# A change to a kernel

A Trainium2 kernel in Tile. Each change is traced through the code before it is run; then its result is given, and at the end why.

## The inputs

From the reference program:

~~~python
D_MODEL = 2048
BATCH = 1
SEQ = 512
DEPTH = 1
CHUNK = 64
Q_BLOCK = 128
SB_HEADS = 8
SB_HEAD_DIM = 128
D_SB = SB_HEADS * SB_HEAD_DIM
D_CONV = D_MODEL // 2
CONV_WIDTH = 31
D_FF = 4 * D_MODEL
EPS = 1e-6
IN_SPLITS = (D_SB, D_SB, D_SB, D_CONV, D_CONV, D_MODEL, D_MODEL)
D_IN = sum(IN_SPLITS)
kernel_name = "stickbreak_conformer_gated_hybrid"
_drawn_inputs = setup_inputs
def setup_inputs(seed: int = 0) -> dict:
    key = jax.random.key(seed)
    ks = jax.random.split(key, 17)
    L = DEPTH
    nrm = lambda k, shape, fan_in: jax.random.normal(k, shape, jnp.float32) * (fan_in ** -0.5)
    gain = lambda k, shape: 1.0 + 0.02 * jax.random.normal(k, shape, jnp.float32)
    small = lambda k, shape: 0.02 * jax.random.normal(k, shape, jnp.float32)
    return {
        "x": jax.random.normal(ks[0], (BATCH, SEQ, D_MODEL), jnp.float32),
        "g_pre_mix": gain(ks[1], (L, D_MODEL)),
        "w_in": nrm(ks[2], (L, D_MODEL, D_IN), D_MODEL),
        "b_in": small(ks[3], (L, D_IN)),
        "w_dw": nrm(ks[4], (L, CONV_WIDTH, D_CONV), CONV_WIDTH),
        "b_dw": small(ks[5], (L, D_CONV)),
        "g_conv_ln": gain(ks[6], (L, D_CONV)),
        "b_conv_ln": small(ks[7], (L, D_CONV)),
        "w_sb_out": nrm(ks[8], (L, D_SB, D_MODEL), D_SB),
        "w_conv_out": nrm(ks[9], (L, D_CONV, D_MODEL), D_CONV),
        "w_o": nrm(ks[10], (L, D_MODEL, D_MODEL), D_MODEL),
        "g_post_mix": gain(ks[11], (L, D_MODEL)),
        "g_pre_mlp": gain(ks[12], (L, D_MODEL)),
        "w_up": nrm(ks[13], (L, D_MODEL, D_FF), D_MODEL),
        "w_down": nrm(ks[14], (L, D_FF, D_MODEL), D_FF),
        "g_post_mlp": gain(ks[15], (L, D_MODEL)),
    }
def setup_inputs(seed=0):
    import zlib
    import numpy as np
    out = dict(_drawn_inputs(seed))
    spreads = {}
    factors = {'g_pre_mix': 2.985,
     'g_conv_ln': 15.006,
     'b_conv_ln': 15.854,
     'g_post_mix': 10.698,
     'g_pre_mlp': 42.163,
     'g_post_mlp': 55.548,
     'b_in': 4.075,
     'b_dw': 5.563}
    for name, (base, spread) in spreads.items():
        noise = np.random.default_rng([zlib.crc32(name.encode()), seed]).standard_normal(out[name].shape)
        drawn = base * np.exp(spread * noise) if base else spread * noise
        out[name] = __import__('jax').numpy.asarray(drawn.astype(out[name].dtype))
    for name, factor in factors.items():
        out[name] = (out[name] * factor).astype(out[name].dtype)
    return out
~~~

## The kernel

This version passes the check below. Parts that the changes do not touch are left out, as marked.

~~~python
import math
from contextlib import ExitStack
import concourse.bass as bass
import concourse.tile as tile
from concourse import mybir
from concourse._compat import with_exitstack
F32 = mybir.dt.float32
F32R = mybir.dt.float32r
AF = mybir.ActivationFunctionType
ALU = mybir.AluOpType
P = 128
D = 2048
T = 512
KT = D // P
H = 8
DC = 1024
# ... lines 17 to 19 left out
HALF = 8
# ... lines 21 to 33 left out
def block_kernel(ctx: ExitStack, tc: tile.TileContext, xT, xt, w_qkgg, w_v, b_v, par, w_sb, w_cv, w_o, w_up, w_dn, g_post, g_post2, out):
    nc = tc.nc
    V, S, G, PE = nc.vector, nc.scalar, nc.gpsimd, nc.tensor
    cpool = ctx.enter_context(tc.tile_pool(name="cpool", bufs=1))
    wpool = ctx.enter_context(tc.tile_pool(name="wpool", bufs=3))
    spool = ctx.enter_context(tc.tile_pool(name="spool", bufs=32))
    rpool = ctx.enter_context(tc.tile_pool(name="rpool", bufs=18))
    psg = ctx.enter_context(tc.tile_pool(name="psg", bufs=4, space=bass.MemoryType.PSUM))
    psa = ctx.enter_context(tc.tile_pool(name="psa", bufs=4, space=bass.MemoryType.PSUM))
    def wide(name, dt=F32R):
        return spool.tile([P, 2 * T], dt, tag="s", name=name)
    def st2(name, dt=F32R):
        t = wide(name, dt)
        return t[:, :T], t[:, T:]
    def rt(name, dt=F32):
        return rpool.tile([P, T], dt, tag="r", name=name)
    def et(name, dt=F32):
        return rpool.tile([P, T], dt, tag="e", bufs=4, name=name)
    def pg(name):
        return psg.tile([P, T], F32, tag="pg", name=name)
    def pa(name):
        return psa.tile([P, T], F32, tag="pa", name=name)
    def f32(ap):
        return ap.bitcast(F32)
    def split(hi, lo, src):
        S.activation(hi, src, AF.Copy)
        V.tensor_tensor(out=lo, in0=src, in1=f32(hi), op=ALU.subtract)
    def load_w(src, name):
        with tc.high_priority(offset=AHEAD):
            raw = wpool.tile([P, HALF * P], F32, tag="raw", name=f"raw_{name}")
            nc.sync.dma_start(raw, src)
            hi = wpool.tile([P, HALF * P], F32R, tag="whi", name=f"whi_{name}")
            lo = wpool.tile([P, HALF * P], F32R, tag="wlo", name=f"wlo_{name}")
            split(hi, lo, raw)
        return hi, lo
    def mm3(ps, wh, wl, xh, xl, start, stop):
        PE.matmul(ps, lhsT=wh, rhs=xh, start=start, stop=False)
        PE.matmul(ps, lhsT=wh, rhs=xl, start=False, stop=False)
        PE.matmul(ps, lhsT=wl, rhs=xh, start=False, stop=stop)
    def strip(name, halves, X, bank=pg):
        ps = bank(f"ps_{name}")
        n = len(halves) * HALF
        for i, src in enumerate(halves):
            wh, wl = load_w(src, f"{name}_{i}")
            for k in range(HALF):
                kt = i * HALF + k
                cs = slice(k * P, (k + 1) * P)
# ... lines 81 to 87 left out
    def col(name, i=0):
        c = _COLS[name] + i
        return par_sb[:, c:c + 1]
# ... lines 91 to 102 left out
    ident = f32(eye)
    epsc = cpool.tile([P, 1], F32, name="epsc")
    V.memset(epsc, EPS)
    def rsqrt4(name, ps, n):
        w = ps.shape[-1]
        v = cpool.tile([P, w], F32, tag="rsv", bufs=2, name=f"{name}_v")
        r = cpool.tile([P, w], F32, name=f"{name}_r")
        q = cpool.tile([P, w], F32, tag="rsq", bufs=2, name=f"{name}_q")
        last = S.activation(q, ps, AF.Sqrt, scale=1.0 / n, bias=epsc)
        V.tensor_scalar(out=v, in0=ps, scalar1=1.0 / n, scalar2=EPS, op0=ALU.mult, op1=ALU.add)
        V.reciprocal(out=r, in_=q)
        V.tensor_tensor(out=q, in0=r, in1=r, op=ALU.mult)
        V.scalar_tensor_tensor(out=q, in0=q, scalar=-0.5, in1=v, op0=ALU.mult, op1=ALU.mult)
        V.scalar_tensor_tensor(out=r, in0=q, scalar=1.5, in1=r, op0=ALU.add, op1=ALU.mult)
        return r, last
    def spread(dst, c4, name):
        w = c4.shape[-1]
        ps = pa(f"{name}_sp")
# ... lines 121 to 125 left out
    def tokcol(srcs, name):
        w = srcs[0].shape[-1] // P
        ps = pa(f"{name}_tc")
# ... lines 129 to 132 left out
    def rms(dst, srcs, name):
        c4, last = rsqrt4(name, tokcol(srcs, name), D)
# ... lines 135 to 145 left out
    V.tensor_scalar(out=wrm, in0=cst[:, 0:1].to_broadcast([P, T]), scalar1=0.0, scalar2=None, op0=ALU.mult)
    wps = pa("wps")
    for i in range(WARM):
        PE.matmul(wps, lhsT=wrm[:, 0:P], rhs=wrm, start=True, stop=True)
    X = []
# ... lines 151 to 155 left out
        S.activation(xh, xr, AF.Identity, scale=col("g_pre", kt))
        V.scalar_tensor_tensor(out=xl, in0=xr, scalar=col("g_pre", kt), in1=f32(xh), op0=ALU.mult, op1=ALU.subtract)
        accum_sq(ssx, xr, kt, "ssx")
        X.append((xh, xl))
    def load_wv(g, j):
        raw = wpool.tile([P, 2 * T], F32, tag="raw", name=f"raw_v{g}_{j}")
        hi = wpool.tile([P, 2 * T], F32R, tag="whi", name=f"whi_v{g}_{j}")
        lo = wpool.tile([P, 2 * T], F32R, tag="wlo", name=f"wlo_v{g}_{j}")
        parts = (slice(0, T), slice(T, 2 * T)) if g == 0 and j == 0 else (slice(0, 2 * T),)
        for i, cs in enumerate(parts):
# ... lines 166 to 174 left out
    def v_mm(pss, g, j, wh, wl):
        for kk in range(2):
            kt = 2 * j + kk
# ... lines 178 to 193 left out
    for j in range(KT // 2):
        wh, wl = load_wv(0, j)
        v_mm(pss0, 0, j, wh, wl)
    with tc.high_priority(offset=AHEAD):
        rcol, last = rms(rstd1, [ssx], "rms1")
    pss1 = [pa(f"psv1_{t}") for t in range(4)]
    for j in range(KT // 2):
        with tc.high_priority(offset=AHEAD):
            wh, wl = load_wv(1, j)
# ... lines 203 to 206 left out
    O = []
    V.tensor_scalar(out=rstdq, in0=rstd1, scalar1=inv, scalar2=None, op0=ALU.mult)
    bq = cpool.tile([P, H], F32, name="bq")
    V.tensor_scalar(out=bq, in0=par_sb[:, _COLS["b_q"]:_COLS["b_q"] + H], scalar1=inv, scalar2=None, op0=ALU.mult)
    def qk(i, bias, scale, name):
        ps = strip_in(i, X)
        t = et(f"t_{name}")
        V.tensor_tensor(out=t, in0=ps, in1=scale, op=ALU.mult)
        hi, lo = st2(name)
        S.activation(hi, t, AF.Identity, bias=bias)
        V.scalar_tensor_tensor(out=lo, in0=t, scalar=bias, in1=f32(hi), op0=ALU.add, op1=ALU.subtract)
# ... lines 218 to 220 left out
    def attention(h, q, k, vs):
# ... lines 222 to 230 left out
        for b in range(3):
# ... lines 232 to 238 left out
            hi, lo = rt(f"sh{h}_{b}", F32R), rt(f"sl{h}_{b}", F32R)
# ... lines 240 to 246 left out
        for b in range(3):
# ... lines 248 to 260 left out
            V.tensor_tensor(out=z[b][:, :w], in0=z[b][:, :w], in1=sf[b][:, :w], op=ALU.subtract)
            e_ = S.activation(z[b][:, :w], z[b][:, :w], AF.Exp)
            hi, lo = rt(f"ah{h}_{b}", F32R), rt(f"al{h}_{b}", F32R)
            split(hi[:, :w], lo[:, :w], z[b][:, :w])
            ah.append(hi)
            al.append(lo)
        po = pa(f"po{h}")
        for kb in range(4):
            b, c0 = BLK[kb]
            n = T - kb * P
            mm3(po[:, kb * P:], vs[kb][0][:, hd], vs[kb][1][:, hd], ah[b][:, c0:c0 + n], al[b][:, c0:c0 + n], kb == 0, kb == 3)
        oh, ol = st2(f"o{h}")
        split(oh, ol, po)
        O.append((oh, ol))
# ... lines 275 to 277 left out
    for h in range(H):
        vs = vs0 if h < 4 else vs1
        q = qk(h, bq[:, h:h + 1], rstdq, f"q{h}")
        k = qk(8 + h, col("b_k", h), rstd1, f"k{h}")
        with tc.high_priority(offset=2 * AHEAD):
            last_exp = attention(h, q, k, vs)
    def gated(ps, bias, name, t=None):
        t = t or et(f"gt_{name}")
        V.tensor_tensor(out=t, in0=ps, in1=rstd1, op=ALU.mult)
        gated.last = S.activation(t, t, AF.Sigmoid, bias=bias)
        return t
    s1 = cpool.tile([P, T], F32, tag="stat", bufs=4, name="s1")
    s2 = cpool.tile([P, T], F32, tag="stat", bufs=4, name="s2")
    ACC = []
    bg = []
    def conv(c, u, acc):
        V.tensor_scalar(out=acc, in0=u, scalar1=col("w_dw", c * CW + CW - 1), scalar2=col("b_dw", c), op0=ALU.mult, op1=ALU.add)
        for j in range(CW - 1):
            sft = CW - 1 - j
            V.scalar_tensor_tensor(out=acc[:, sft:], in0=u[:, :T - sft], scalar=col("w_dw", c * CW + j), in1=acc[:, sft:], op0=ALU.mult, op1=ALU.add)
            yield
        if c == 0:
            V.tensor_copy(s1, acc)
        else:
            V.tensor_tensor(out=s1, in0=s1, in1=acc, op=ALU.add)
        yield
    def glu(c):
        psx = strip_in(16 + c, X)
        u = rt(f"u{c}")
        V.tensor_tensor(out=u, in0=psx, in1=rstd1, op=ALU.mult)
        psb = strip_in(24 + c, X)
        if c < 2:
            with tc.issue_after(last_exp.ins):
                sg = gated(psb, col("b_b", c), f"glu{c}")
        else:
            sg = gated(psb, col("b_b", c), f"glu{c}")
        V.scalar_tensor_tensor(out=u, in0=u, scalar=col("b_a", c), in1=sg, op0=ALU.add, op1=ALU.mult)
        acc = rt(f"acc{c}")
        ACC.append(acc)
        bg.append(conv(c, u, acc))
    def drain(n):
        while n > 0 and bg:
            try:
                next(bg[0])
                n -= 1
            except StopIteration:
                bg.pop(0)
    for c in range(8):
        glu(c)
        drain(14)
    SW = []
    def swish():
        mu = cpool.tile([P, T], F32, tag="stat", bufs=4, name="mu")
        mu4 = cpool.tile([P, 4], F32, name="mu4")
        V.tensor_scalar(out=mu4, in0=tokcol([s1], "lnm"), scalar1=1.0 / DC, scalar2=None, op0=ALU.mult)
        spread(mu, mu4, "lnm")
        yield
        for c in range(8):
            V.tensor_tensor(out=ACC[c], in0=ACC[c], in1=mu, op=ALU.subtract)
            accum_sq(s2, ACC[c], c, "lnv")
            yield
            yield
        rl4, _ = rsqrt4("lnr", tokcol([s2], "lnv"), DC)
        spread(mu, rl4, "lnr")
        yield
        for c in range(8):
            V.tensor_tensor(out=ACC[c], in0=ACC[c], in1=mu, op=ALU.mult)
            sg = rt(f"lsg{c}")
            S.activation(sg, ACC[c], AF.Sigmoid, scale=col("g_ln", c), bias=col("b_ln", c))
            S.activation(ACC[c], ACC[c], AF.Identity, scale=col("g_ln", c), bias=col("b_ln", c))
            yield
            V.tensor_tensor(out=sg, in0=sg, in1=ACC[c], op=ALU.mult)
            SW.append(sg)
            yield
    bg.append(swish())
    M, MM = [], []
    for e in range(KT):
        ps = strip_in(32 + e, X)
        sg = gated(ps, col("b_gs", e), f"gs{e}")
        po = strip(f"sb{e}", [w_sb[e]], O)
        if e < KT // 2:
            MM.append(wide(f"m{e}", F32))
        m = MM[e % 8][:, (e // 8) * T:(e // 8 + 1) * T]
        V.tensor_tensor(out=m, in0=po, in1=sg, op=ALU.mult)
        M.append(m)
        drain(14)
    drain(1000)
    U = []
    for c in range(8):
        uh, ul = st2(f"u{c}")
        split(uh, ul, SW[c])
        U.append((uh, ul))
    sgs = []
    for e in range(KT):
        ps = strip_in(48 + e, X)
        sgs.append(gated(ps, col("b_gc", e), f"gc{e}", rt(f"sgc{e}")))
    with tc.issue_after(gated.last.ins):
        S.preload_act_table_set("sqrt_and_others")
    HT = T // 2
    KC = 8
# ... lines 378 to 395 stand in the diff
            self.twb = [wide(f"{name}_tw{i}", F32) for i in range(4)]
            self.raw, self.tw, self.t1, self.w = {}, {}, {}, {}
            self.n_load = self.n_tw = self.n_t1 = 0
            self.later = []
            self.loads = []
            for b, m in self.steps:
                L = [("b22", (1, 1), (3, 7)), ("b11", (0, 0), (1, 6)), ("b21", (1, 0), (4, 2))]
# ... lines 403 to 409 stand in the diff
                return self.banks[4 * (b[1] % 2) + o]
            o = (o - 2 * b[1] - b[2]) % 4
            return self.banks[2 * o:2 * o + 2]
        def load_next(self):
            (b, key, m), ij, _ = self.loads[self.n_load]
            self.raw[b, key, m] = wpool.tile([P, 2 * T], F32, tag="raw", name=f"raw_{self.name}{self.n_load}")
            nc.sync.dma_start(self.raw[b, key, m], self.w_src(b, m, *ij))
            self.n_load += 1
        def tw_next(self):
            b, m = self.steps[self.n_tw]
            t = self.tw[b, m] = self.twb[self.n_tw % 4]
            nc.sync.dma_start(t, self.w_src(b, m, 0, 1))
            if b[0] == "u":
                nc.gpsimd.dma_start(t, self.w_src(b, m, 1, 1), accum_op=ALU.add)
            self.n_tw += 1
        def t1_next(self, tile=None):
            b, m = self.steps[self.n_t1]
            t = self.t1[b, m] = tile or self.t1b[0 if (b, m) == (self.end, 3) else self.n_t1 % 2]
            for j, q in ((1, nc.sync), (0, nc.gpsimd)):
                for n in range(2):
                    cs = slice(n * T, (n + 1) * T)
                    q.dma_start(t[n], self.w_src(b, m, 0, j)[:, cs], **({"accum_op": ALU.add} if j == 0 else {}))
            self.n_t1 += 1
# ... lines 433 to 445 stand in the diff
            lo = wpool.tile([P, 2 * T], F32R, tag="wlo", name=f"wlo_{self.name}{self.at[u]}")
            if p == 5:
                for n in range(2):
                    cs = slice(n * T, (n + 1) * T)
                    split(hi[:, cs], lo[:, cs], self.t1[b, m][n])
            else:
# ... lines 452 to 457 stand in the diff
            bk = self.bank(b, p)
            if b[0] == "u":
                for k in range(KC):
                    a = self.forms[b[0], LEFT[p], k]
                    cs = slice(k * P, (k + 1) * P)
                    PE.matmul(bk, lhsT=wh[:, cs], rhs=a, start=part == 1 and k == 0, stop=k == KC - 1, skip_group_check=True)
# ... lines 464 to 470 stand in the diff
                ws, ts_ = slice(k2 * T, (k2 + 1) * T), slice(t * P, (t + 1) * P)
# ... lines 472 to 478 stand in the diff
                    self.load_next()
                    self.tw_next()
                self.t1_next()
                self.tw_next()
                self.t1_next()
                for i in range(-AH, N + 3):
                    for j in ((i + AH + 1,) if i > -AH else (0, 1)):
                        if j < N:
                            self.grow(self.un[j])
                    if 1 <= i <= N:
                        post(i, self.un[i - 1])
                    if i + AH < N:
                        u = self.un[i + AH]
                        self.prep(u)
                        while self.n_load < len(self.loads) and all(self.at[x] + (0 if x[3] in (7, 6, 4) else 1) <= i + AH + 1 for x in self.loads[self.n_load - 3][2]):
                            self.load_next()
                        if u[3] == 5 and self.n_t1 < len(self.steps) and (u[0] != self.end or u[2] == 0):
                            self.t1_next()
                        if u[3] == 4 and self.n_tw < len(self.steps):
                            self.tw_next()
                    for job in [x for x in self.later if x[0] <= i]:
                        self.later.remove(job)
                        job[1]()
                    beside(i)
# ... lines 503 to 508 stand in the diff
        V.tensor_tensor(out=s["s3"], in0=a11, in1=a21, op=ALU.subtract)
        yield
        V.scalar_tensor_tensor(out=s["s2"], in0=s["s1"], scalar=-1.0, in1=a11, op0=ALU.mult, op1=ALU.subtract)
        V.scalar_tensor_tensor(out=s["s4"], in0=a12, scalar=-1.0, in1=s["s2"], op0=ALU.mult, op1=ALU.subtract)
# ... lines 513 to 546 stand in the diff
    dpool = ctx.enter_context(tc.tile_pool(name="dpool", bufs=1, space=bass.MemoryType.DRAM))
# ... lines 548 to 555 stand in the diff
    def square_y(t, n):
# ... lines 557 to 581 stand in the diff
        if b == mo.end and part == 1:
# ... lines 583 to 606 stand in the diff
        for t in range(2):
            c, x, y, z = (t, 2 * e), (t, 2 * e + 1), (2 + t, 2 * e), (2 + t, 2 * e + 1)
            if p == 7:
                S.activation(yt(*z), bk[t], AF.Copy)
                V.tensor_tensor(out=Y[z], in0=Y[z], in1=mo.bank(b, 3)[t], op=ALU.subtract)
            if p == 1:
                if t not in UY:
                    UY[t] = rt(f"uy{t}")
                S.activation(UY[t], bk[t], AF.Copy)
            if p == 6:
                V.tensor_tensor(out=UY[t], in0=UY[t], in1=bk[t], op=ALU.add)
            if p == 5:
                V.tensor_tensor(out=yt(*x), in0=UY[t], in1=bk[t], op=ALU.add)
                V.tensor_tensor(out=Y[z], in0=Y[z], in1=Y[x], op=ALU.add)
            if p == 4:
                V.tensor_tensor(out=yt(*y), in0=UY[t], in1=bk[t], op=ALU.add)
# ... lines 623 to 669 stand in the diff
        spread(rstd2, c4, "rms2")
    NK = NF // (2 * KC)
    NE = D // (2 * T)
    PLAIN = 4
    NQ = NF // 2
    dF = [dpool.tile([P, 7 * HT], F32, name=f"dF{i}") for i in range(NQ)]
    def spill(i, F, sb):
        yield from four_sums(F, {"s3": sb[0][:, :HT], "s4": sb[0][:, HT:], "s1": sb[1][:, :HT], "s2": sb[1][:, HT:]})
        nc.sync.dma_start(dF[i][:, 0:2 * HT], sb[0])
        nc.sync.dma_start(dF[i][:, 2 * HT:4 * HT], sb[1])
        nc.sync.dma_start(dF[i][:, 4 * HT:5 * HT], F[0][:, :HT])
        nc.sync.dma_start(dF[i][:, 5 * HT:7 * HT], F[1])
        yield
    for i in range(PLAIN):
        F = []
        for f in (2 * i, 2 * i + 1):
            ps = psu[f] if f < FIRST else strip(f"up{f}", [w_up[f, 0], w_up[f, 1]], HG, pa if f == 4 else pg)
            r = et(f"fr{f}")
            V.scalar_tensor_tensor(out=r, in0=ps, scalar=0.0, in1=rstd2, op0=ALU.max, op1=ALU.mult)
            F.append(rt(f"f{f}"))
            S.activation(F[-1], r, AF.Square)
        list(spill(i, F, [rt(f"sb{i}_{n}") for n in range(2)]))
    UF = {}
    def both(t, o):
        return t.rearrange("p (h n) -> p h n", h=2)[:, :, o:o + HT]
    for k in range(KC):
        h1, h2 = X1[k], X1[k + KC]
        list(four_sums((h1, h2), {"s2": h1[:, :HT], "s3": h1[:, HT:], "s4": h2[:, :HT], "s1": h2[:, HT:]}))
        hi = wide(f"s23_{k}")
        split(hi[:, :T], hi[:, T:], h1)
        UF["u", "s2", k], UF["u", "s3", k] = both(hi, 0), both(hi, HT)
        if k % 2 == 0:
            pair = wide(f"s4_{k}")
        o = (k % 2) * HT
        split(pair[:, o:o + HT], pair[:, T + o:T + o + HT], h2[:, :HT])
        UF["u", "s4", k] = both(pair, o)
        for name, kt, o in (("a11", k, 0), ("s1", k, HT), ("a12", k + KC, 0), ("a22", k + KC, HT)):
            UF["u", name, k] = both(HT2[kt], o)
    BLK_U = [("u", q) for q in range(PLAIN, NQ)]
    BLK_D = [("d", c, e) for c in range(NK) for e in range(NE)]
    FORM = dict(UF)
# ... lines 711 to 717 stand in the diff
    def after_u(i, u):
        b, _, _, p = u
        bk = {x: bank(b, x) for x in (3, 7, 1, 6)}
        if p == 3:
            UT[b] = (rt(f"uz{b[1]}"), [rt(f"f{2 * b[1] + n}") for n in range(2)], [rt(f"sb{b[1]}_{n}") for n in range(2)])
        uz, F, sb = UT[b]
        U, Z = uz[:, :HT], uz[:, HT:]
        def relu(n, op):
            V.scalar_tensor_tensor(out=F[n], in0=F[n], scalar=0.0, in1=rstd2, op0=op, op1=ALU.mult)
            later.append((i + 2 - n, lambda: S.activation(F[n], F[n], AF.Square)))
        def plus(dst, a, x, sign=ALU.add):
            V.tensor_tensor(out=dst, in0=a, in1=bk[x][:, :HT], op=sign)
            V.tensor_tensor(out=dst, in0=dst, in1=bk[x][:, HT:], op=sign)
        if p == 7:
            S.activation(Z, bk[7][:, :HT], AF.Copy)
            V.tensor_tensor(out=Z, in0=Z, in1=bk[7][:, HT:], op=ALU.add)
            plus(Z, Z, 3, ALU.subtract)
        if p == 6:
            S.activation(U, bk[1][:, :HT], AF.Copy)
            V.tensor_tensor(out=U, in0=U, in1=bk[1][:, HT:], op=ALU.add)
            plus(U, U, 6)
        if p == 5:
            plus(F[1][:, :HT], U, 3)
            V.tensor_tensor(out=F[1][:, HT:], in0=F[1][:, :HT], in1=Z, op=ALU.add)
            relu(1, ALU.min)
        if p == 4:
            plus(F[0][:, HT:], U, 7)
        if p == 2:
            S.activation(F[0][:, :HT], bk[1][:, :HT], AF.Copy)
            V.tensor_tensor(out=F[0][:, :HT], in0=F[0][:, :HT], in1=bk[1][:, HT:], op=ALU.add)
            relu(0, ALU.max)
            steps = spill(b[1], F, sb)
            later.append((i + 3, lambda: next(steps)))
            later.append((i + 4, lambda: [next(steps) for _ in range(2)]))
    def form_load(c, step, k, raw):
        c0, w = {1: (0, 2 * HT), 2: (3 * HT, 2 * HT), 3: (5 * HT, 2 * HT), 4: (2 * HT, HT)}[step]
        for n in range(2 * HT // w):
            row = dF[c * KC + (k if step < 4 else 2 * k + n)]
            nc.sync.dma_start(raw[:, n * w:(n + 1) * w], row[:, c0:c0 + w])
        return c, step, k, raw
    def form_split(job):
        c, step, k, raw = job
        names = {1: ("s3", "s4"), 2: ("s2", "a11"), 3: ("a12", "a22"), 4: ("s1", "s1")}[step]
        hi, lo = st2(f"ft{c}_{step}_{k}")
        split(hi, lo, raw)
        for n, name in enumerate(names):
            FORM["d", name, k if step < 4 else 2 * k + n] = halves((hi, lo), n * HT)
    ACC = {}
    def acc(name, e, t):
        if (name, e, t) not in ACC:
            ACC[name, e, t] = rt(f"acc_{name}{e}{t}") if len(ACC) < 18 else cpool.tile([P, T], F32, tag="stat", bufs=4, name=f"acc_{name}{e}{t}")
        return ACC[name, e, t]
    def add(dst, src, sign=ALU.add, first=False):
        if first:
            S.activation(dst, src, AF.Copy)
        else:
            V.tensor_tensor(out=dst, in0=dst, in1=src, op=sign)
    ssp = cpool.tile([P, 16], F32, name="ssp")
    LATE, JUNK, done = {}, [], set()
    def square(t, n, src):
        S.activation(JUNK[0], src, AF.Square, accum_out=ssp[:, 4 * t + n:4 * t + n + 1])
    def half(key, n):
        return LATE[key, n // 2][n % 2]
    def gain(src, t, n):
        V.tensor_tensor(out=src, in0=src, in1=half("g", n), op=ALU.mult)
        done.add((t, n))
    def late_loads(jobs):
        for key, n2 in jobs:
            LATE[key, n2] = st2(f"late_{key}_{n2}", F32)
            for n in (2 * n2, 2 * n2 + 1):
                cs = slice(n * T, (n + 1) * T)
                nc.sync.dma_start(half(key, n), g_post2[cs].partition_broadcast(P) if key == "g" else x1T[key][:, cs])
    def finish(t):
        ss = cpool.tile([P, 1], F32, name=f"ss3_{t}")
        V.tensor_reduce(out=ss, in_=ssp[:, 4 * t:4 * t + 4], op=ALU.add, axis=mybir.AxisListType.X)
        r, _ = rsqrt4(f"rms3{t}", ss, D)
        rn = cpool.tile([P, 1], F32, name=f"rn3_{t}")
        V.tensor_scalar(out=rn, in0=r, scalar1=-1.0, scalar2=None, op0=ALU.mult)
        for n in (0, 1, 3, 2):
            a = ACC[("cx" if t < 2 else "yz")[n % 2], n // 2, t % 2]
            if (t, n) in done:
                V.scalar_tensor_tensor(out=a, in0=a, scalar=(r, rn)[n % 2], in1=half(t, n), op0=ALU.mult, op1=ALU.add)
            else:
                V.scalar_tensor_tensor(out=a, in0=a, scalar=(r, rn)[n % 2], in1=half("g", n), op0=ALU.mult, op1=ALU.mult)
                V.tensor_tensor(out=a, in0=a, in1=half(t, n), op=ALU.add)
            nc.sync.dma_start(out[t * P:(t + 1) * P, n * T:(n + 1) * T], a)
    def after_d(i, u):
        b, part, m, p = u
        _, c, e = b
        first, last = c == 0, c == NK - 1
        if b == END and part == 1:
            if p == 6:
                if m == 0:
                    JUNK.append(STG[0])
# ... lines 812 to 818 left out
        bk = bank(b, p)
# ... lines 820 to 827 left out
        A = {name: [acc(name, e, t) for t in range(2)] for name in {7: "z", 1: "u", 6: "uxyz" if last else "u", 5: "xz" if last else "x", 4: "y", 2: "c"}.get(p, "")}
        for t in range(2):
            if p == 7:
                add(A["z"][t], bk[t], first=first)
                add(A["z"][t], bank(b, 3)[t], ALU.subtract)
# ... lines 833 to 866 left out
    def post(i, u):
# ... lines 868 to 870 left out
    def beside(i):
# ... lines 872 to 876 left out
        while pend_load and pend_load[0][0] <= i and len(pend_split) < (5 if len(pend_load[0][2]) > 1 else len(STG)):
            _, c, job = pend_load.pop(0)
            big = wide(f"fraw{i}", F32) if len(job) > 1 else None
            for n, (step, k) in enumerate(job):
                if big is None:
                    raw = STG[state["form"] % len(STG)]
                    state["form"] += 1
                else:
                    raw = big[:, n * T:(n + 1) * T]
                pend_split.append((max(i + WAIT, DOWN - 5), form_load(c, step, k, raw)))
    def ending(i, u):
        b, part, m, p = u
# ... lines 889 to 924 left out
        "w_up": strips(np.asarray(w_up)[0]),
# ... lines 926 to 936 left out
~~~

## The check

Each version is built for the chip and then run in the instruction-level simulator with its race detector on. The run must end, and the outputs must be finite and agree with the reference within bounds. A version can fail by a data race, a semaphore race, a deadlock, NaN or inf, wrong values, a read of memory that it has not written, or a refusal by the build. The simulator fills memory that was never written with NaN and refuses most reads of bytes that still belong to an earlier tile. Tile gives a tile its slot at its first write; tiles of one tag take their slots in the order in which the code first writes them, while other ready work may be reordered; a deadlock over slots is found when the kernel is built.

## Change 1, to the kernel above

~~~diff
--- before.py
+++ after.py
@@ -378,18 +378,18 @@
     AH = 2
     LEFT = {1: "a11", 2: "a12", 3: "s4", 4: "a22", 5: "s1", 6: "s2", 7: "s3"}
     FIRSTS = (3, 7, 1, 6)
-    def units(b, end=False):
+    def units(b, end=None):
         if b[0] == "u":
             return [(b, 1 if p in FIRSTS else 2, 0, p) for p in (3, 7, 1, 6, 5, 4, 2)]
         one = [(b, 1, m, p) for m in range(4) for p in FIRSTS]
         if end:
-            return one + [(b, 2, m, p) for m in range(4) for p in (5, 4)] + [(b, 2, t, 2) for t in range(2)]
+            return one + [(b, 2, m, p) for m in range(4) for p in (5, 4)] + [(b, 2, n, 2) for n in range(2 if end == "rows" else 4)]
         return one + [(b, 2, m, p) for m in range(4) for p in (5, 4, 2)]
     class Machine:
-        def __init__(self, name, blocks, w_src, forms, t1b):
+        def __init__(self, name, blocks, w_src, forms, t1b, last):
             self.name, self.w_src, self.forms, self.t1b = name, w_src, forms, t1b
-            self.end = blocks[-1]
-            self.un = [u for b in blocks for u in units(b, b == self.end)]
+            self.end, self.rows = blocks[-1], last == "rows"
+            self.un = [u for b in blocks for u in units(b, last if b == self.end else None)]
             self.at = {u: i for i, u in enumerate(self.un)}
             self.steps = [(b, m) for b in blocks for m in range(1 if b[0] == "u" else 4)]
             self.banks = [pa(f"{name}_bk{i}") for i in range(4)] + [pg(f"{name}_bk{i}") for i in range(4, 8)]
@@ -403,7 +403,8 @@
                 for key, ij, ps in L if b[0] == "u" else L[:2]:
                     self.loads.append(((b, key, m), ij, [(b, 1 if p in FIRSTS else 2, m, p) for p in ps]))
                 if b[0] != "u" and m == 3:
-                    self.loads += [((b, "b21", n), (1, 0), [(b, 2, n, p) for p in ((4,) if b == self.end else (4, 2))]) for n in range(4)]
+                    ps = (4, 2) if b != self.end else (4,) if self.rows else (2,)
+                    self.loads += [((b, "b21", n), (1, 0), [(b, 2, n, p) for p in ps]) for n in range(4)]
         def bank(self, b, p):
             o = {3: 0, 5: 0, 7: 1, 4: 1, 1: 2, 2: 2, 6: 3}[p]
             if b[0] == "u":
@@ -433,13 +434,15 @@
         def grow(self, u):
             b, _, m, p = u
             by = {7: "b22", 6: "b11", 4: "b21"}.get(p)
+            if (b, p) == (self.end, 4) and not self.rows:
+                return
             if by and (b[0], p) != ("u", 7):
                 V.tensor_tensor(out=self.tw[b, m], in0=self.tw[b, m], in1=self.raw[b, by, m], op=ALU.add)
         def prep(self, u):
             b, _, m, p = u
-            if (b, p) == (self.end, 2):
+            if (b, p) == (self.end, 2) and self.rows:
                 return
-            if (b, p) == (self.end, 4):
+            if (b, p) == (self.end, 4) and self.rows:
                 self.w[b, m] = wide(f"whi_{self.name}_end{m}"), wide(f"wlo_{self.name}_end{m}")
                 split(*self.w[b, m], self.raw[b, "b21", m])
             hi = wpool.tile([P, 2 * T], F32R, tag="whi", name=f"whi_{self.name}{self.at[u]}")
@@ -452,6 +455,8 @@
                 key = {3: "b22", 1: "b11", 2: "b21"}.get(p)
                 split(hi, lo, self.raw[b, key, m] if key else self.tw[b, m])
             self.w[u] = (hi, lo)
+            if (b, p) == (self.end, 6) and not self.rows:
+                nc.gpsimd.dma_start(self.tw[b, m], self.w_src(b, m, 1, 0), accum_op=ALU.add)
         def product(self, u):
             b, part, m, p = u
             wh, wl = self.w.pop(u, (None, None))
@@ -464,7 +469,7 @@
                     PE.matmul(bk[:, HT:], lhsT=wl[:, cs], rhs=a[:, 0], start=False, stop=k == KC - 1, skip_group_check=True)
                 return
             todo = [(m, wh, wl, k2, t) for k2 in range(2) for t in range(2)]
-            if (b, p) == (self.end, 2):
+            if (b, p) == (self.end, 2) and self.rows:
                 todo = [(n, *self.w[b, n], k2, m) for n in range(4) for k2 in range(2)]
             for m, wh, wl, k2, t in todo:
                 k = 2 * m + k2
@@ -472,7 +477,7 @@
                 ah, al = self.forms[b[0], LEFT[p], k]
                 for n, (a, w) in enumerate(((ah, wh), (ah, wl), (al, wh))):
                     PE.matmul(bk[t], lhsT=a[:, ts_], rhs=w[:, ws], start=part == 1 and k == 0 and n == 0, stop=k == KC - 1 and n == 2, skip_group_check=True)
-        def run(self, post, beside, ending):
+        def run(self, post, beside, ending, after=None):
             N = len(self.un)
             with tc.manual_schedule():
                 for n in range(3):
@@ -503,6 +508,8 @@
                     if 0 <= i < N:
                         self.product(self.un[i])
                         ending(i, self.un[i])
+                if after:
+                    after()
     def four_sums(h, s):
         a11, a21, a12, a22 = h[0][:, :HT], h[0][:, HT:], h[1][:, :HT], h[1][:, HT:]
         V.tensor_tensor(out=s["s1"], in0=a22, in1=a21, op=ALU.subtract)
@@ -513,34 +520,53 @@
         yield
     def halves(hl, o=0):
         return hl[0][:, o:o + HT], hl[1][:, o:o + HT]
-    MF = {}
+    MF, TWO = {}, {}
+    FEW = 6
+    def merge(e, po):
+        V.tensor_tensor(out=sgs[e], in0=po, in1=sgs[e], op=ALU.mult)
+        V.tensor_tensor(out=M[e], in0=M[e], in1=sgs[e], op=ALU.add)
+    def left_forms(k):
+        h1, h2 = M[k], M[k + KC]
+        pair = st2(f"ma2_{k}")
+        MF["o", "a12", k], MF["o", "a22", k] = halves(pair), halves(pair, HT)
+        split(*pair, h2)
+        yield
+        sums = four_sums((h1, h2), {"s2": h1[:, :HT], "s3": h1[:, HT:], "s4": h2[:, :HT], "s1": h2[:, HT:]})
+        next(sums)
+        yield
+        pair = st2(f"ma1_{k}")
+        MF["o", "a11", k], MF["o", "s3", k] = halves(pair), halves(pair, HT)
+        split(*pair, h1)
+        yield
+        next(sums)
+        yield
+        if k % 2 == 0:
+            TWO[k // 2] = st2(f"ms2_{k}")
+        MF["o", "s2", k] = halves(TWO[k // 2], (k % 2) * HT)
+        split(*MF["o", "s2", k], h1[:, :HT])
+        pair = st2(f"ms4_{k}") if k < 4 else (rt(f"ms4h_{k}", F32R), rt(f"ms4l_{k}", F32R))
+        MF["o", "s4", k], MF["o", "s1", k] = halves(pair), halves(pair, HT)
+        split(*pair, h2)
+        yield
+    still = []
     for k in range(KC):
         for e in (k, k + KC):
             po = strip(f"cv{e}", [w_cv[e]], U)
-            V.tensor_tensor(out=sgs[e], in0=po, in1=sgs[e], op=ALU.mult)
-            V.tensor_tensor(out=M[e], in0=M[e], in1=sgs[e], op=ALU.add)
-        h1, h2 = M[k], M[k + KC]
-        pair = st2(f"ma2_{k}")
-        split(*pair, h2)
-        MF["o", "a12", k], MF["o", "a22", k] = halves(pair), halves(pair, HT)
-        sums = four_sums((h1, h2), {"s2": h1[:, :HT], "s3": h1[:, HT:], "s4": h2[:, :HT], "s1": h2[:, HT:]})
-        next(sums)
-        pair = st2(f"ma1_{k}")
-        split(*pair, h1)
-        MF["o", "a11", k], MF["o", "s3", k] = halves(pair), halves(pair, HT)
-        next(sums)
-        if k % 2 == 0:
-            two = st2(f"ms2_{k}")
-        MF["o", "s2", k] = halves(two, (k % 2) * HT)
-        split(*MF["o", "s2", k], h1[:, :HT])
-        pair = st2(f"ms4_{k}")
-        split(*pair, h2)
-        MF["o", "s4", k], MF["o", "s1", k] = halves(pair), halves(pair, HT)
+            if k < KC - 1:
+                merge(e, po)
+            else:
+                still.append((0, lambda e=e, po=po: merge(e, po)))
+        steps = left_forms(k)
+        if k < FEW:
+            list(steps)
+        else:
+            still += [(1 + 5 * (k - FEW) + n, lambda steps=steps: next(steps)) for n in range(5)]
     sy = cpool.tile([P, 16], F32, name="sy")
     sx = cpool.tile([P, 16], F32, name="sx")
     four = [et(f"o_e{i}") for i in range(4)]
     stat4 = [cpool.tile([P, T], F32, tag="stat", bufs=4, name=f"o_stat{i}") for i in range(3)]
-    mo = Machine("o", [("o", 0, 0), ("o", 0, 1)], lambda b, m, i, j: w_o[b[2], i, j, m], MF, [four[:2], stat4[:2]])
+    mo = Machine("o", [("o", 0, 0), ("o", 0, 1)], lambda b, m, i, j: w_o[b[2], i, j, m], MF, [four[:2], stat4[:2]], "k")
+    mo.later += still
     GY, junk = four[2:], stat4[2]
     Y, UY, XT = {}, {}, {}
     gained = set()
@@ -548,8 +574,14 @@
     x1T = [dpool.tile([P, D], F32, name=f"x1T{t}") for t in range(4)]
     def yt(t, n):
         if (t, n) not in Y:
-            Y[t, n] = rt(f"y{t}_{n}")
+            if n > 1 and (t // 2, n) != (1, 2):
+                if (t // 2, n) not in YS:
+                    YS[t // 2, n] = st2(f"y{t}_{n}", F32)
+                Y[t, n] = YS[t // 2, n][t % 2]
+            else:
+                Y[t, n] = rt(f"y{t}_{n}")
         return Y[t, n]
+    YS = {}
     def gy_load(e):
         for n in range(2):
             nc.sync.dma_start(GY[n], g_post[(2 * e + n) * T:(2 * e + n + 1) * T].partition_broadcast(P))
@@ -557,25 +589,28 @@
         S.activation(junk, Y[t, n], AF.Square, accum_out=sy[:, 4 * t + n:4 * t + n + 1])
     def gain_y(t, n):
         V.tensor_tensor(out=Y[t, n], in0=Y[t, n], in1=GY[n % 2], op=ALU.mult)
-        gained.add((t, n))
-    def rownorm(name, sums, t):
-        ss = cpool.tile([P, 1], F32, name=f"{name}_ss{t}")
-        V.tensor_reduce(out=ss, in_=sums[:, 4 * t:4 * t + 4], op=ALU.add, axis=mybir.AxisListType.X)
-        r, _ = rsqrt4(f"{name}{t}", ss, D)
-        rn = cpool.tile([P, 1], F32, name=f"{name}_rn{t}")
+    def rownorm(t):
+        ss = cpool.tile([P, 2], F32, name=f"rmsy_ss{t}")
+        V.tensor_reduce(out=ss, in_=sy[:, 4 * t:4 * t + 8].rearrange("p (t n) -> p t n", t=2), op=ALU.add, axis=mybir.AxisListType.X)
+        r, _ = rsqrt4(f"rmsy{t}", ss, D)
+        rn = cpool.tile([P, 2], F32, name=f"rmsy_rn{t}")
         V.tensor_scalar(out=rn, in0=r, scalar1=-1.0, scalar2=None, op0=ALU.mult)
         return r, rn
-    def row_x1(t):
-        rr = rownorm("rmsy", sy, t)
-        for n in (0, 1, 3, 2):
-            y = Y[t, n]
-            if (t, n) in gained:
-                V.scalar_tensor_tensor(out=y, in0=y, scalar=rr[n % 2], in1=XT[t, n // 2][n % 2], op0=ALU.mult, op1=ALU.add)
-            else:
-                V.scalar_tensor_tensor(out=y, in0=y, scalar=rr[n % 2], in1=GY[n % 2], op0=ALU.mult, op1=ALU.mult)
-                V.tensor_tensor(out=y, in0=y, in1=XT[t, n // 2][n % 2], op=ALU.add)
-            S.activation(junk, y, AF.Square, accum_out=sx[:, 4 * t + n:4 * t + n + 1])
-            nc.sync.dma_start(x1T[t][:, n * T:(n + 1) * T], y)
+    def add_x(t, n, rr):
+        V.scalar_tensor_tensor(out=Y[t, n], in0=Y[t, n], scalar=rr[n % 2][:, t % 2:t % 2 + 1], in1=XT[t, n // 2][n % 2], op0=ALU.mult, op1=ALU.add)
+        nc.sync.dma_start(x1T[t][:, n * T:(n + 1) * T], Y[t, n])
+    FIRST = 2
+    WUP = [[], []]
+    raws = {}
+    def w_first(n):
+        f, i = divmod(n, 2)
+        if n not in raws:
+            raws[n] = wide(f"raw_up{f}_{i}", F32)
+            nc.sync.dma_start(raws[n], w_up[f, i])
+            return
+        hi, lo = wide(f"hi_up{f}_{i}"), wide(f"lo_up{f}_{i}")
+        split(hi, lo, raws[n])
+        WUP[f] += [(hi, lo, slice(k * P, (k + 1) * P)) for k in range(HALF)]
     def post_o(i, u):
         b, part, m, p = u
         e = b[2]
@@ -583,24 +618,26 @@
             if p == 6:
                 if m == 0:
                     mo.t1_next(st2("o_t1x", F32))
-                for t, n2 in [[(2, 0), (2, 1)], [(3, 0), (3, 1), (0, 0)], [(0, 1), (1, 0), (1, 1)], []][m]:
-                    XT[t, n2] = st2(f"xt{t}_{n2}", F32)
-                    for n in range(2):
-                        nc.sync.dma_start(XT[t, n2][n], xt[t * P:(t + 1) * P, (2 * n2 + n) * T:(2 * n2 + n + 1) * T])
                 if m == 3:
                     gy_load(1)
+            if p == 1 and m < 3:
+                w_first(m)
             if m > 0:
                 t = FIRSTS.index(p)
+                if p == 6:
+                    w_first(m - 1)
                 for n in range(2):
                     if m == 1:
                         square_y(t, n)
-                    if m == 2:
+                    if m == 2 + n:
                         gain_y(t, n)
-        if (b, p) == (mo.end, 2):
-            S.activation(yt(m, 2), mo.bank(b, p)[m], AF.Copy)
-            square_y(m, 2)
-            row_x1(m)
-            return
+        if b == mo.end and part == 2:
+            for t, n2 in {(0, 5): [(2, 0)], (0, 4): [(2, 1)], (1, 5): [(3, 0)], (1, 4): [(3, 1)], (2, 5): [(0, 0)], (2, 4): [(1, 0)], (3, 5): [(0, 1)], (3, 4): [(1, 1)]}.get((m, p), ()):
+                XT[t, n2] = st2(f"xt{t}_{n2}", F32)
+                for n in range(2):
+                    nc.sync.dma_start(XT[t, n2][n], xt[t * P:(t + 1) * P, (2 * n2 + n) * T:(2 * n2 + n + 1) * T])
+            if p == 5 and m < 2:
+                w_first(3)
         if m < 3:
             return
         bk = mo.bank(b, p)
@@ -623,47 +660,76 @@
             if p == 2:
                 S.activation(yt(*c), bk[t], AF.Copy)
             if b == mo.end:
-                for tn in {5: (x, z), 4: (y,)}.get(p, ()):
+                for tn in {5: (z, x), 4: (y,), 2: (c,)}.get(p, ()):
                     square_y(*tn)
-                    gain_y(*tn)
-        if (b, p) == (mo.end, 4):
-            row_x1(2)
-            row_x1(3)
+        if b == mo.end and p == 5:
+            for t in (2, 3):
+                gain_y(t, 3)
+        if b == mo.end and p == 4:
+            for t in (2, 3):
+                gain_y(t, 2)
+            rr = rownorm(2)
+            for n in range(4):
+                for t in (2, 3):
+                    add_x(t, n, rr)
+            for t in range(2):
+                gain_y(t, 3)
+    HG, HT2, X1, psu = [], [], [], []
+    def border():
+        psu.extend(pg(f"ps_up{f}") for f in range(FIRST))
+        for kt in range(KT):
+            HT2.append(wide(f"h{kt}"))
+            HG.append((HT2[-1][:, :T], HT2[-1][:, T:]))
+            X1.append(et(f"h1_{kt}") if kt in (2, 3) else rt(f"h1_{kt}"))
+        for h in (1, 0):
+            hs = slice(h * HT, (h + 1) * HT)
+            ps = {}
+            work = []
+            if h == 1:
+                rr = []
+                work.append(lambda: rr.extend(rownorm(0)))
+                for n in (0, 1, 3, 2):
+                    for t in range(2):
+                        if n == 2:
+                            work.append(lambda t=t: gain_y(t, 2))
+                        work.append(lambda t=t, n=n: add_x(t, n, rr))
+            def turn(j):
+                ps[j] = pa(f"xt{h}_{j}")
+                for n in range(2):
+                    kt = 2 * j + n
+                    for t in range(2):
+                        o = n * HT + t * P
+                        PE.transpose(ps[j][:, o:o + P], Y[2 * h + t, kt // 4][:, (kt % 4) * P:(kt % 4 + 1) * P], ident)
+            def parts(j):
+                src = [(2 * j + n, ps[j][:, n * HT:(n + 1) * HT]) for n in range(2)]
+                for kt, a in src:
+                    S.activation(HG[kt][0][:, hs], a, AF.Identity, scale=col("g_pre2", kt))
+                    V.scalar_tensor_tensor(out=HG[kt][1][:, hs], in0=a, scalar=col("g_pre2", kt), in1=f32(HG[kt][0][:, hs]), op0=ALU.mult, op1=ALU.subtract)
+                for kt, a in src:
+                    S.activation(X1[kt][:, hs], a, AF.Identity, scale=col("g_pre2", kt))
+            turn(0)
+            parts(0)
+            turn(1)
+            for j in range(KT // 2):
+                if j + 1 < KT // 2:
+                    parts(j + 1)
+                if j + 2 < KT // 2:
+                    turn(j + 2)
+                for kt in (2 * j, 2 * j + 1):
+                    for _ in range(1):
+                        if work:
+                            work.pop(0)()
+                    for f in range(FIRST):
+                        wh, wl, cs = WUP[f][kt]
+                        mm3(psu[f][:, hs], wh[:, cs], wl[:, cs], HG[kt][0][:, hs], HG[kt][1][:, hs], kt == 0, kt == KT - 1)
+            assert not work
+        for t in (2, 3, 0, 1):
+            for n in range(4):
+                S.activation(junk, Y[t, n], AF.Square, accum_out=sx[:, 4 * t + n:4 * t + n + 1])
     gy_load(0)
-    mo.run(post_o, lambda i: None, lambda i, u: None)
-    def load_s(halves_, name):
-        w = []
-        for i, src in enumerate(halves_):
-            raw = wpool.tile([P, HALF * P], F32, tag="raw", name=f"raw_{name}_{i}")
-            nc.sync.dma_start(raw, src)
-            for j in range(2):
-                hi, lo = st2(f"w_{name}_{i}{j}")
-                split(hi, lo, raw[:, j * T:(j + 1) * T])
-                w += [(hi, lo, slice(k * P, (k + 1) * P)) for k in range(4)]
-        return w
-    FIRST = 2
-    WUP = {0: load_s([w_up[0, 0], w_up[0, 1]], "up0"), 1: []}
-    for i in range(2):
-        wh, wl = load_w(w_up[1, i], f"up1_{i}")
-        WUP[1] += [(wh, wl, slice(k * P, (k + 1) * P)) for k in range(HALF)]
-    psu = [pg(f"ps_up{f}") for f in range(FIRST)]
-    HG, HT2, X1 = [], [], []
-    for kt in range(KT):
-        ps = pa(f"xt{kt}")
-        for t in (2, 3, 0, 1):
-            PE.transpose(ps[:, t * P:(t + 1) * P], Y[t, kt // 4][:, (kt % 4) * P:(kt % 4 + 1) * P], ident)
-        HT2.append(wide(f"h{kt}"))
-        HG.append((HT2[-1][:, :T], HT2[-1][:, T:]))
-        S.activation(HG[kt][0], ps, AF.Identity, scale=col("g_pre2", kt))
-        V.scalar_tensor_tensor(out=HG[kt][1], in0=ps, scalar=col("g_pre2", kt), in1=f32(HG[kt][0]), op0=ALU.mult, op1=ALU.subtract)
-        X1.append(et(f"h1_{kt}") if kt in (2, 3) else rt(f"h1_{kt}"))
-        S.activation(X1[kt], ps, AF.Identity, scale=col("g_pre2", kt))
-        for f in range(FIRST):
-            wh, wl, cs = WUP[f][kt]
-            mm3(psu[f], wh[:, cs], wl[:, cs], HG[kt][0], HG[kt][1], kt == 0, kt == KT - 1)
+    mo.run(post_o, lambda i: None, lambda i, u: None, border)
     ss2 = cpool.tile([P, 4], F32, name="ss2")
-    for t in range(4):
-        V.tensor_reduce(out=ss2[:, t:t + 1], in_=sx[:, 4 * t:4 * t + 4], op=ALU.add, axis=mybir.AxisListType.X)
+    V.tensor_reduce(out=ss2, in_=sx.rearrange("p (t n) -> p t n", t=4), op=ALU.add, axis=mybir.AxisListType.X)
     rstd2 = cpool.tile([P, T], F32, tag="stat", bufs=4, name="rstd2")
     with tc.high_priority(offset=AHEAD):
         c4, _ = rsqrt4("rms2", ss2, D)
@@ -711,7 +777,7 @@
     four = [et(f"mlp_e{i}") for i in range(4)]
     stat2 = [cpool.tile([P, T], F32, tag="stat", bufs=4, name=f"mlp_stat{i}") for i in range(2)]
     STG = four[2:]
-    md = Machine("mlp", BLK_U + BLK_D, lambda b, m, i, j: w_up[2 * b[1] + j, i] if b[0] == "u" else w_dn[b[1], b[2], i, j, m], FORM, [four[:2], stat2])
+    md = Machine("mlp", BLK_U + BLK_D, lambda b, m, i, j: w_up[2 * b[1] + j, i] if b[0] == "u" else w_dn[b[1], b[2], i, j, m], FORM, [four[:2], stat2], "rows")
     DOWN = 7 * len(BLK_U)
     later, bank, END = md.later, md.bank, md.end
     UT = {}
~~~

### Trace

1. Hunks in order.
   - `units`, `Machine.__init__`, `loads`: the last block's part 2 ends in four `p == 2` units for `"k"` and two for `"rows"`.
   - `grow`, `prep`, `product`: the old ending is kept under `self.rows`. For `"k"`, `tw` gets b21 by an accumulating DMA.
   - `run`: gains `after`, called after the loop.
   - Left forms: a generator. k = 6 and 7 and the merges of e = 7 and 15 go to `mo.later`. `ms4` for k ≥ 4 moves from tag "s" to two "r" tiles.
   - `yt`: some Y tiles become halves of "s" tiles.
   - `rownorm`, `add_x`, `w_first`: new or rewritten. `post_o`: XT loads move to part 2.
   - `border`: transposes, norms and first up-products by column halves, then all squares for `sx`.
   - `md` gets `"rows"`.

2. Do the four `p == 2` units have weights? `loads` gives `ps = (2,)` for the end, and `self.at[(b, 2, n, 2)]` exists for n = 0..3. `prep` no longer returns early, so it splits `raw[b, "b21", m]`. For p = 4 `grow` returns, and the addend comes from `nc.gpsimd.dma_start(self.tw[b, m], self.w_src(b, m, 1, 0), accum_op=ALU.add)`. That is issued from the Pool queue, where the Trainium skill's DMA page puts accumulation. The DMA follows p = 6's `split(hi, lo, ...self.tw[b, m])` in code order on the same tile, and Tile tracks that dependency. This holds.

3. Are the deferred forms ready in time? The merges run at i = 0. `left_forms(6)` runs at 1..5 and `left_forms(7)` at 6..10. The generator has five yields and is advanced five times. Products with m = 3 read k = 6, 7, first at unit 12, i = 12. `later` runs before `product` in each trip. In time, by two trips.

4. Could the pending `cv7` and `cv15` PSUM tiles block the machine's banks? Block ("o",0,0) uses banks 0–3 (pa) for units 0 and 1, banks 4,5 (pg) at i = 2, and 6,7 at i = 3. Two pg slots are held by the pending merges until i = 0, so they are free in code order before i = 2.

5. Tag "s", 32 slots. After k = 5: U 8, MM 2, forms 6+6+3+4 = 19, total 29. U goes: 21. `twb` adds 4, k = 6 adds 3, k = 7 adds 2: 30, then the two MM tiles leave: 28 (forms 24 + tw 4).
   In the end block's part 1, raw 0 and then t1x make at most 30. Each finished m frees two `ma1` and one `ms2`, so raw, hi/lo and YS tiles fit; part 1 ends at 24. Part 2 adds raw 3, its hi/lo and XT while `ms4` and `ma2` tiles leave.
   At border: WUP 8, YS 3, XT 4 (t = 0, 1), HT2 16 = 31. Under the limit.

6. Tag "r", 18 slots, up to the border. `ms4h/ms4l` for k = 4..7: 8. Block e = 0 writes Y[t, 0] and Y[t, 1] for four t: 8. UY: 2. Total 18, exactly full.
   In block e = 1, `n > 1 and (t // 2, n) != (1, 2)` sends z, x and c to YS; only y = (2,2), (3,2) takes "r". These come after p = 4, m = 3. The last read of s1 for k = 4, 5 is p = 5, m = 2, so slots are back by then. No blockage here.

7. Tag "r" in the border. The forms and UY are finished. Live "r" tiles are Y[0..3, 0], Y[0..3, 1], Y[2,2], Y[3,2]: 10. Free: 8.
   `X1.append(et(f"h1_{kt}") if kt in (2, 3) else rt(f"h1_{kt}"))` asks 14 "r" tiles, and all of them are first written in the pass h = 1, by `S.activation(X1[kt][:, hs], a, AF.Identity, ...)`. X1 stays live past the border, for h = 0 and the later `four_sums`.
   First trip: kt = 0, 1 take two slots (kt = 2, 3 use tag "e"). Middle: kt = 4..9 take six more, all 8 used. `parts(5)` then writes X1[10].

8. Does any Y leave before that? The transposes of Y[2,0], Y[3,0], Y[2,1], Y[3,1] (and of n = 2) are issued by `turn` by then, and the DMA to `x1T` was issued in `add_x`. If those were the last readers, six slots would return and 8 + 6 = 14 would just suffice.
   But the last reader is elsewhere: after both h passes, `for t in (2, 3, 0, 1): for n in range(4): S.activation(junk, Y[t, n], AF.Square, accum_out=...)`. That reads every Y, so no Y is released until then. The t = 0, 1 tiles are also needed by h = 0.

9. Can those squares run early? They are written on ScalarE after the X1 writes of both passes. `if after: after()` stands inside `with tc.manual_schedule():`, whose name and use mean that the written order is kept, and the ScalarE queue is strict FIFO by the Trainium skill's TensorE page. X1[10]'s first write on ScalarE then waits for a "r" slot, and every candidate slot waits for a square behind it on that queue. That is a cycle. Only if the builder lifted the t = 2, 3 squares ahead would it open; the printed lines give no such lift.

10. Was the old code different? `row_x1` squared each row right after it was formed, before the transposes, so the transposes were Y's last readers. The new border removed that.

11. Remaining places. `work` holds 1 + 8 + 2 = 11 items and there are 16 chances to pop, so `assert not work` holds. `psu[f][:, hs]` opens one group for h = 1, closes it, then opens h = 0; `start` clears bits and not data, so the first half stands. `rownorm`'s [P, 2] output matches the [P, 2, 4] reduction, and `add_x` takes column t % 2. Transposes sit in SBUF to PSUM, three of four pa slots live.

12. Weighing: weights, forms, PSUM and "s" close. The "r" demand of 24 against 18 before any release is met on the written order, when slots are allotted at build. The forecast is a slot deadlock at X1[10].

Verdict before the run: it deadlocks (chance of passing: 9 in 100).

### Result

The version deadlocked.

~~~text
DeadlockException: Deadlock detected!
Tile whi_up3_1_9247 (needed by I-9249, InstActivation from kernel.py::59) is waiting for a slot of tag 'whi' of pool 'wpool' (bufs=3); all of that tag's slots are held by whi_up2_0_9152, whi_up2_1_9182, whi_up3_0_9217.
Tile raw_up5_0_9355 (needed by I-9356, InstDMACopy from kernel.py::64) is waiting for a slot of tag 'raw' of pool 'wpool' (bufs=3); all of that tag's slots are held by raw_up3_1_9245, raw_up4_0_9290, raw_up4_1_9320.
Tile h1_10_8646 (needed by I-8795, InstActivation from kernel.py::709) is waiting for a slot of tag 'r' of pool 'rpool' (bufs=18); all of that tag's slots are held by h1_0_8626, h1_1_8628, h1_4_8634, h1_5_8636, h1_6_8638, h1_7_8640, h1_8_8642, h1_9_8644, y0_0_8006, y0_1_7961, y1_0_8008, y1_1_7964, y2_0_7985, y2_1_7717, y2_2_8523, y3_0_7987, y3_1_7720, y3_2_8526.
If the tiles on a line above must be live at the same time, raise bufs= for their tag or give some of them another tag.
  line 999, in kernel: with tile.TileContext(nc, schedule_with_timeline_sim=True) as tc:
~~~

## Trying a fix

Steps 7 to 9 hold: `h1_10` meets eight h1 and ten y tiles; six y2/y3 tiles await trailing squares. Those squares belong after the transposes, in `turn`. Separately, `gy_load(1)` precedes `gain_y(3, 1)` at m = 3, p = 6, giving wrong gains; it must follow.

~~~diff
--- before.py
+++ after.py
@@ -619,6 +619,4 @@
                 if m == 0:
                     mo.t1_next(st2("o_t1x", F32))
-                if m == 3:
-                    gy_load(1)
             if p == 1 and m < 3:
                 w_first(m)
@@ -632,4 +630,6 @@
                     if m == 2 + n:
                         gain_y(t, n)
+                if (m, p) == (3, 6):
+                    gy_load(1)
         if b == mo.end and part == 2:
             for t, n2 in {(0, 5): [(2, 0)], (0, 4): [(2, 1)], (1, 5): [(3, 0)], (1, 4): [(3, 1)], (2, 5): [(0, 0)], (2, 4): [(1, 0)], (3, 5): [(0, 1)], (3, 4): [(1, 1)]}.get((m, p), ()):
@@ -701,4 +701,8 @@
                         o = n * HT + t * P
                         PE.transpose(ps[j][:, o:o + P], Y[2 * h + t, kt // 4][:, (kt % 4) * P:(kt % 4 + 1) * P], ident)
+                if h == 1 and j % 2:
+                    for t in (2, 3):
+                        n = j // 2
+                        S.activation(junk, Y[t, n], AF.Square, accum_out=sx[:, 4 * t + n:4 * t + n + 1])
             def parts(j):
                 src = [(2 * j + n, ps[j][:, n * HT:(n + 1) * HT]) for n in range(2)]
@@ -724,5 +728,5 @@
                         mm3(psu[f][:, hs], wh[:, cs], wl[:, cs], HG[kt][0][:, hs], HG[kt][1][:, hs], kt == 0, kt == KT - 1)
             assert not work
-        for t in (2, 3, 0, 1):
+        for t in range(2):
             for n in range(4):
                 S.activation(junk, Y[t, n], AF.Square, accum_out=sx[:, 4 * t + n:4 * t + n + 1])
~~~

`turn(1)`, `turn(3)` and `turn(5)` precede `parts(5)`, so six "r" slots can return for exactly the six remaining X1 tiles; the 18 slots then suffice with no spare. All sixteen sx columns are still written once, from rows already holding x1. The moved gain load is ordered after its last old reader. The main risk is tag "s", at 31 of 32 in the border, or a fault in the later phase that the deadlock hid. Passing is likelier than not. Chance of passing: 77 in 100.

The patched version passed the check.

The run confirms the early squares cure the deadlock; it was not made on a chip. The eight row-2 and row-3 squares leave the closing pass. The `gy_load` move corrects a gain by the printed lines, but no run tested it alone. "31 of 32 in the border" is false as a peak: eleven `work` pops precede `parts(7)`, so XT is gone, and `turn(7)` has made the last reads of the tile that holds `Y[2, 3]` and `Y[3, 3]`, leaving 8 + 2 + 16 = 26.

## Why change 1 failed

The rule comes from the code and the message: a slot returns only after its tile's last reader, and a reader queued on ScalarE behind the write that needs the slot never runs. Before the change `row_x1` squared each row as it was formed, ahead of every X1 write, so the transposes read Y last and each Y left in time.

On a chip. The build stops while the instructions are being ordered, so no program exists and nothing reaches a chip.

The trace in hindsight. Steps 7 to 9 decided it and hold.

Step 5's border count of 31 is false as a peak. In written order the XT tiles are gone before the last two HT2 tiles are written, and with the trailing squares all three YS tiles stay, so the peak would be 8 + 3 + 16 = 27; the limit is kept either way.

Step 11's "three of four pa slots live" holds only where TensorE runs ahead of `parts`: in written order `parts(j + 1)` reads its tile before `turn(j + 2)` writes the next.

Step 9 rested on a guess, that the name and use of `tc.manual_schedule()` mean the written order is kept; the deadlock bears this out here. Step 2's accumulating DMA is unchanged in the patched version, which passed.

The trace missed that `gy_load(1)` refills `GY[1]` before `gain_y(3, 1)` reads it. `g_post` is drawn as 10.698 times a gain of 1 with spread 0.02, so the wrong slice differs by only a few percent, and a check with bounds may not show it.

To carry over. When reads such as the sum-of-squares pass are moved to the end of a block, recount each pool tag at every first write in between: a tile stays live until its last moved read. Where the written order is kept, as under `tc.manual_schedule()` here, if all slots of the tag are held and every read that would free one stands behind the write that needs it, on one engine's queue or through a chain of waits, the build deadlocks.
